# A change to a kernel

A Trainium2 kernel in Tile. Each change is traced through the code before it is run; then its result is given, and at the end why.

## The inputs

From the reference program:

~~~python
D_MODEL = 2048
BATCH = 1
SEQ = 256
DEPTH = 2
GRID_W = 64
N_MIXERS = 2
HEAD_DIM = 128
A_HEADS = 16
A_KV_HEADS = 4
ROPE_THETA = 10000.0
A_Q_BLOCK = 128
A_QKV_WIDTH = (A_HEADS + 2 * A_KV_HEADS) * HEAD_DIM
B_GROUPS = ((128, 1), (512, 4), (2048, 16))
B_HEADS_PER_GROUP = 8
B_Q_BLOCK = 64
B_WIDTH = len(B_GROUPS) * B_HEADS_PER_GROUP * HEAD_DIM
B_QKV_WIDTH = 3 * B_WIDTH
REL_BUCKETS = 32
REL_MAX_DISTANCE = 1024
D_FF = 5632
CONV_WIDTH = 3
EPS = 1e-6
NEG_INF = -1e30
N_A_LAYERS = (DEPTH + 1) // 2
N_B_LAYERS = DEPTH // 2
kernel_name = "hybrid_axial_gqa_dilated_convffn_encoder"
_drawn_inputs = setup_inputs
def setup_inputs(seed: int = 0) -> dict:
    key = jax.random.key(seed)
    ks = jax.random.split(key, 16)
    f32 = jnp.float32
    nrm = lambda k, shape, sc: jax.random.normal(k, shape, f32) * sc
    return {
        "x": jax.random.normal(ks[0], (BATCH, SEQ, D_MODEL), f32),
        "a_w_qkv": nrm(ks[1], (N_A_LAYERS, D_MODEL, A_QKV_WIDTH), D_MODEL ** -0.5),
        "a_w_o": nrm(ks[2], (N_A_LAYERS, A_HEADS * HEAD_DIM, D_MODEL), (A_HEADS * HEAD_DIM) ** -0.5),
        "a_q_gain": 1.0 + nrm(ks[3], (N_A_LAYERS, HEAD_DIM), 0.02),
        "a_k_gain": 1.0 + nrm(ks[4], (N_A_LAYERS, HEAD_DIM), 0.02),
        "b_w_qkv": nrm(ks[5], (N_B_LAYERS, D_MODEL, B_QKV_WIDTH), D_MODEL ** -0.5),
        "b_w_o": nrm(ks[6], (N_B_LAYERS, B_WIDTH, D_MODEL), B_WIDTH ** -0.5),
        "rel_bias": nrm(ks[7], (REL_BUCKETS, len(B_GROUPS) * B_HEADS_PER_GROUP), 0.5),
        "mix_norm": 1.0 + nrm(ks[8], (DEPTH, D_MODEL), 0.02),
        "ffn_norm": 1.0 + nrm(ks[9], (DEPTH, D_MODEL), 0.02),
        "w_up": nrm(ks[10], (DEPTH, D_MODEL, 2 * D_FF), D_MODEL ** -0.5),
        "conv_w": nrm(ks[11], (DEPTH, CONV_WIDTH, 2 * D_FF), CONV_WIDTH ** -0.5),
        "conv_b": nrm(ks[12], (DEPTH, 2 * D_FF), 0.01),
        "w_down": nrm(ks[13], (DEPTH, D_FF, D_MODEL), D_FF ** -0.5),
        "final_norm": 1.0 + nrm(ks[14], (D_MODEL,), 0.02),
    }
def setup_inputs(seed=0):
    import zlib
    import numpy as np
    out = dict(_drawn_inputs(seed))
    spreads = {}
    factors = {'a_q_gain': 8.0,
     'a_k_gain': 8.0,
     'mix_norm': 8.0,
     'conv_b': 5.507,
     'final_norm': 21.625,
     'ffn_norm': 4.929,
     'rel_bias': 3.565}
    for name, (base, spread) in spreads.items():
        noise = np.random.default_rng([zlib.crc32(name.encode()), seed]).standard_normal(out[name].shape)
        drawn = base * np.exp(spread * noise) if base else spread * noise
        out[name] = __import__('jax').numpy.asarray(drawn.astype(out[name].dtype))
    for name, factor in factors.items():
        out[name] = (out[name] * factor).astype(out[name].dtype)
    return out
~~~

## The kernel

This version passes the check below. Parts that the changes do not touch are left out, as marked.

~~~python
from contextlib import ExitStack
import concourse.bass as bass
import concourse.tile as tile
from concourse import mybir
from concourse._compat import with_exitstack
F32 = mybir.dt.float32
F32R = mybir.dt.float32r
AF = mybir.ActivationFunctionType
ALU = mybir.AluOpType
AX = mybir.AxisListType
P = 128
D = 2048
NT = 256
NKT = D // P
EPS = 1e-6
NPAIR = 11
NROW = 32 * NPAIR
HALVES = ((0, 6), (6, 11))
SCALE = 128.0 ** -0.5
NRAW, NHL = 4, 4
AHEAD = 60
NWARM = 11
QC = [(q, c) for q in range(4) for c in range(4)]
BY_POOL, BY_ACT, BY_DVE = QC[:7], QC[7:13], QC[13:]
@with_exitstack
def tile_encoder(ctx: ExitStack, tc: tile.TileContext, x, xT, w_a, w_ao, q_gain, k_gain, w_b, w_bo,
                 rel_bias, gains, w_up, conv, w_down, final_norm, rope, ident_c, onehot, out):
    nc = tc.nc
    PS = bass.MemoryType.PSUM
    cpool = ctx.enter_context(tc.tile_pool(name="cpool", bufs=1))
    hpool = ctx.enter_context(tc.tile_pool(name="hpool", bufs=1))
    spool = ctx.enter_context(tc.tile_pool(name="spool", bufs=1))
    small = ctx.enter_context(tc.tile_pool(name="small", bufs=2))
    accp = ctx.enter_context(tc.tile_pool(name="accp", bufs=4, space=PS))
    psp = ctx.enter_context(tc.tile_pool(name="psp", bufs=4, space=PS))
    dpool = ctx.enter_context(tc.tile_pool(name="dpool", bufs=1, space=bass.MemoryType.DRAM))
    ident = cpool.tile([P, P], F32, name="ident")
    gain = cpool.tile([P, 4, NKT], F32, name="gain")
    nhalf = cpool.tile([P, 8], F32, name="nhalf")
    act0 = cpool.tile([P, 8], F32, name="act0")
# ... lines 41 to 44 left out
    h = hpool.tile([P, 2, D], F32, name="h")
    uid = [0]
    def nm(s):
        uid[0] += 1
        return f"{s}_{uid[0]}"
    def ps_tile():
        return psp.tile([P, 512], F32, tag="ps", name=nm("ps"))
    turn = [0]
    def copy(o, i):
        turn[0] ^= 1
        if turn[0]:
            nc.scalar.activation(o, i, AF.Copy)
        else:
            nc.vector.tensor_copy(o, i)
    pending, spare, beside = [], [], []
    def start(gen):
        if next(gen, StopIteration) is not StopIteration:
            pending.append(gen)
    def step(mid=False):
        if mid:
            beside[:] = [g for g in beside if next(g, StopIteration) is not StopIteration]
            return
        while pending:
            if next(pending[0], StopIteration) is not StopIteration:
                return
            pending.pop(0)
        if spare and next(spare[0], StopIteration) is StopIteration:
            spare.pop(0)
    def drain(keep=0):
        while len(pending) > keep or beside:
            step(True)
            if len(pending) > keep:
                step()
    def feed(accs, lhs, kg, wap, first, last, by_m=False, pieces=1, mid=None, begun=()):
        raws, w = [], 2048 // pieces
        for i in range(max(pieces, 2)):
            if pieces < 4 or i % 2 == 0:
                raws.append(spool.tile([P, 2, 512], F32, tag="raw", name=nm("raw"), bufs=NRAW))
# ... lines 83 to 86 left out
            if mid is not None:
                mid(i)
        def mms(order):
            for m, kt in order:
                (wh, wl), j = hls[kt // 2], kt % 2
                xh, xl = lhs[4 * kg + kt][:2]
                st, sp = first and kt == 0 and m not in begun, last and kt == 3
                c = slice(m * P, (m + 1) * P)
                nc.tensor.matmul(accs[m], xh[:, c], wh[:, j, :], start=st, stop=False)
                nc.tensor.matmul(accs[m], xh[:, c], wl[:, j, :], start=False, stop=False)
                nc.tensor.matmul(accs[m], xl[:, c], wh[:, j, :], start=False, stop=sp)
        hls = []
        for s in range(2):
            wh = spool.tile([P, 2, 512], F32R, tag="wh", name=nm("wh"), bufs=NHL)
            wl = spool.tile([P, 2, 512], F32R, tag="wl", name=nm("wl"), bufs=NHL)
# ... lines 102 to 114 left out
    def new_acc():
        return [accp.tile([P, 512], F32, tag="acc", name=nm("acc")) for _ in range(2)]
    def project(w, n, lhs, kgs, by_m=False):
        accs = new_acc()
        for i, kg in enumerate(kgs):
            end = i == len(kgs) - 1
            feed(accs, lhs, kg, w[n, kg], i == 0, end, by_m and end)
        return accs
    def project_last(w, n, lhs, kgs, first_done, last_done):
        accs = new_acc()
        for i, kg in enumerate(kgs[:-2]):
            feed(accs, lhs, kg, w[n, kg], i == 0, False)
        tail = []
        for kg in kgs[-2:]:
            hls = []
            for i in range(2):
                raw, wh, wl = (spool.tile([P, 2, 512], dt, tag=t, name=nm(t), bufs=b)
                               for t, dt, b in (("raw", F32, NRAW), ("wh", F32R, NHL), ("wl", F32R, NHL)))
                nc.sync.dma_start(raw.rearrange("p a c -> p (a c)"), w[n, kg][:, i * 1024:(i + 1) * 1024])
                with tc.high_priority(offset=AHEAD):
                    nc.scalar.activation(wh, raw, AF.Copy)
                    nc.vector.tensor_tensor(wl, raw, wh.bitcast(F32), ALU.subtract)
                hls.append((wh, wl))
            tail.append((kg, hls))
        def mms(o, m, cols, kg, hls, first, last):
            for kt in range(4):
                (wh, wl), j = hls[kt // 2], kt % 2
                xh, xl = lhs[4 * kg + kt][:2]
                c = slice(m * P, (m + 1) * P)
                nc.tensor.matmul(o, xh[:, c], wh[:, j, cols], start=first and kt == 0, stop=False)
                nc.tensor.matmul(o, xh[:, c], wl[:, j, cols], start=False, stop=False)
                nc.tensor.matmul(o, xl[:, c], wh[:, j, cols], start=False, stop=last and kt == 3)
        for i, (kg, hls) in enumerate(tail):
            mms(accs[0], 0, slice(0, 512), kg, hls, False, i == 1)
        first_done(accs[0])
        mms(accs[1], 1, slice(0, 512), *tail[0], False, True)
        parts = []
        for a in range(2):
            o = ps_tile()[:, :NT]
            mms(o, 1, slice(a * NT, (a + 1) * NT), *tail[1], True, True)
            parts.append(o)
        last_done(accs[1], parts)
    def project2(w, n0, n1, lhs, kgs, late, first_done, hook=None, cuts=()):
        a0, a1 = new_acc(), new_acc()
        cuts = (0, *cuts, len(kgs) - late, len(kgs))
        for c0, c1 in zip(cuts, cuts[1:]):
            part, end = range(c0, c1), c1 == len(kgs)
            if end:
                drain()
            for accs, n in ((a0, n0), (a1, n1)):
                for i in part:
                    kg = kgs[i]
                    mid = hook and hook(n == n0, kg)
                    feed(accs, lhs, kg, w[n, kg], i == 0, i == len(kgs) - 1,
                         pieces=4 if hook and i < 2 else 2 if hook else 1, mid=mid)
                if end and n == n0:
                    first_done(a0)
        return a1
    def split_in_order(hi, lo, src):
        tc.keep_in_program_order(nc.scalar.activation(hi, src, AF.Copy))
        tc.keep_in_program_order(nc.vector.tensor_tensor(lo, src, hi.bitcast(F32), ALU.subtract))
    def split(hi, lo, src):
        if lo is None:
            copy(hi, src)
            return
        nc.scalar.activation(hi, src, AF.Copy)
        nc.vector.tensor_tensor(lo, src, hi.bitcast(F32), ALU.subtract)
    def split_scaled(hi, lo, src, sc):
        nc.scalar.activation(hi, src, AF.Copy, scale=sc)
        if lo is None:
            return
        nc.vector.scalar_tensor_tensor(lo, src, sc, hi.bitcast(F32), ALU.mult, ALU.subtract)
    def mm3(o, lhsT, rhs, ls, rs, start, stop):
        (lh, ll), (rh, rl) = lhsT, rhs
        if ll is None:
            nc.tensor.matmul(o, lh[ls], rh[rs], start=start, stop=stop)
            return
        nc.tensor.matmul(o, lh[ls], rh[rs], start=start, stop=False)
        nc.tensor.matmul(o, lh[ls], rl[rs], start=False, stop=False)
        nc.tensor.matmul(o, ll[ls], rh[rs], start=False, stop=stop)
    def pair_tile(pool, shape, tag, bufs=1, whole=False):
        if whole:
            return pool.tile(shape, F32, tag=tag + "h", name=nm(tag), bufs=bufs), None
        return tuple(pool.tile(shape, F32R, tag=tag + c, name=nm(tag + c), bufs=bufs) for c in "hl")
    def new_hT(kt):
        t = hpool.tile([P, 2 * NT], F32R, tag=f"x{kt}", name=nm("xh"))
        return t[:, :NT], t[:, NT:], t
    def pair_slot(kt, shape, dt=F32, name="pr"):
        return hpool.tile(shape, dt, tag=f"a{kt // 2}", name=nm(name))
    def new_slots(kts):
        slots = {}
        for kt in kts[::2]:
            t = pair_slot(kt, [P, 4, NT], F32R, "a")
            for j in range(2):
                slots[kt + j] = t[:, 2 * j], t[:, 2 * j + 1]
        return slots
    def sumsq_cols(ss, n, junk):
        for m in range(2):
            nc.scalar.activation(junk(), h[:, m, n * 512:(n + 1) * 512], AF.Square,
                                 accum_out=ss[:, m, n:n + 1])
    def quad_tile(pool, tag, bufs=1):
        return pool.tile([P, 4, 8, 32], F32, tag=tag, name=nm("quad"), bufs=bufs)
    def wide_tile(pool, tag, bufs=1):
        return pool.tile([P, 8, P], F32, tag=tag, name=nm("wide"), bufs=bufs)
    def quad_T(quad, at, src):
        nc.vector.transpose(quad[:, :, at, :], src.rearrange("p (x c t) -> p c x t", c=4, t=32))
    def quad_move(o, quad, qcs=QC):
        for q, c in qcs:
            nc.gpsimd.tensor_copy(o[32 * c:32 * c + 32, :, 32 * q:32 * q + 32],
                                  quad[32 * q:32 * q + 32, c])
    def block_T(o, s, b, g):
        rows, cols = slice(32 * g, 32 * g + 32), slice(32 * b, 32 * b + 32)
        nc.vector.transpose(o[cols].rearrange("p a (m t) -> p a m t", m=2)[:, :, :, rows],
                            s[rows].rearrange("p m (a c) -> p a m c", c=P)[:, :, :, cols])
    next_space = [None]
    def late_transpose(hT, n, g, pool, tag):
        def put(kt, src):
            hT[kt] = new_hT(kt)
            split_scaled(*hT[kt][:2], src, gain[:, g, kt:kt + 1])
        yield
        if n < 3:
            t = pool.tile([P, 4, NT], F32, tag=tag, name=nm("tT"), bufs=1)
# ... lines 237 to 263 left out
    def rsqrt_mean(dst, ss, n, eps=EPS):
        w = ss.shape[-1]
        ms = small.tile([P, w], F32, tag="ms", name=nm("ms"))
        nc.vector.tensor_scalar(ms, ss, 1.0 / n, eps, op0=ALU.mult, op1=ALU.add)
        nc.gpsimd.tensor_tensor(dst, ms, nhalf[:, :w], ALU.pow)
    warm = spool.tile([P, 2, 512], F32R, tag="wl", name="warm", bufs=NHL)
    nc.vector.memset(warm[:, 0, :].bitcast(F32), 0.0)
    wps = ps_tile()
    for _ in range(NWARM):
        nc.tensor.matmul(wps, warm[:, 0, :P], warm[:, 0, :], start=True, stop=True)
    def finish_rstd(ss):
        tot = small.tile([P, 2], F32, tag="tot", name=nm("tot"))
        nc.vector.tensor_reduce(tot, ss, axis=AX.X, op=ALU.add)
        rstd = small.tile([P, 2], F32, tag="rstd", name=nm("rstd"))
        rsqrt_mean(rstd, tot, D)
        return rstd
    def add_residual(accs, n):
        for m in range(2):
            hs = h[:, m, n * 512:(n + 1) * 512]
            nc.vector.tensor_tensor(hs, accs[m], hs, ALU.add)
    def new_ss():
        return small.tile([P, 2, 4], F32, tag="ss", name=nm("ss"))
    def junk_of(pool):
        return lambda: pool.tile([P, 512], F32, tag="junk", name=nm("junk"))
    def load_taps(l):
        cr = spool.tile([P, 3, P], F32, tag="cr", name=nm("cr"), bufs=1)
        cw = spool.tile([P, NROW], F32, tag="cw", name=nm("cw"), bufs=1)
# ... lines 291 to 293 left out
        def turn():
            yield
            t = ps_tile()
            for a in range(3):
                w = min(P, NROW - a * P)
                nc.tensor.transpose(t[:, a * P:a * P + w], cr[:w, a, :], ident[:w, :w])
            nc.vector.tensor_copy(cw, t[:, :NROW])
        return cw, turn()
    def evac_scaled(pool, accs, rstd, bufs=2):
        o = pool.tile([P, 2, 512], F32, tag="stg", name=nm("stg"), bufs=bufs)
        for m in range(2):
            nc.scalar.activation(o[:, m, :], accs[m], AF.Copy, scale=rstd[:, m:m + 1])
        return o
    def ffn(l, hT, ss_in, cw, g_next, last, side=None):
        with tc.tile_pool(name=nm("fpool"), bufs=1) as fp:
            junk = junk_of(fp)
            next_space[0] = fp, ("quad", 2), ("cv", 1)
            drain(1)
            step()
            rstd = finish_rstd(ss_in)
            part = small.tile([P, 2], F32, tag="part", name=nm("part"), bufs=1)
            hTn, ss = {}, new_ss()
            fins = []
            def fin(c0, c1):
                return fins[c0 // 512][:, c0 % 512:(c1 - 1) % 512 + 1]
            def load_fin():
                for n in range(4):
                    fins.append(hpool.tile([P, 512], F32, tag=f"x{n}", name=nm("fin")))
                    nc.gpsimd.dma_start(fins[n], final_norm[n * 512:(n + 1) * 512].partition_broadcast(P))
            def tap(n, j, i):
                k = 16 * n + 4 * (0, 2, 1, 3)[i] + j
                return cw[:, k:k + 1]
            us = [fp.tile([P, 4, 2, 129], F32, name=nm("u")) for _ in range(3)]
            for u in us:
                nc.gpsimd.memset(u[:, :, 0, P:], 0.0)
            def halves(v):
                return v.rearrange("p (m t) -> p m t", m=2)
            def conv(blk):
# ... lines 332 to 338 left out
                for j in range(4):
                    cj = halves(c[:, j])
                    for i, o in ((0, 0), (2, 1)):
                        nc.vector.scalar_tensor_tensor(cj, halves(flat[:, j, o:o + NT])[:, ::-1], tap(n, j, i), cj,
                                                       ALU.mult, ALU.add)
                    if j == 1:
                        yield
            def turned(s, u):
                quad = quad_tile(fp, "quad", 2)
                for m in range(2):
                    quad_T(quad, slice(m, 8, 2), s[:, m])
                for q, c in QC:
                    nc.gpsimd.tensor_copy(u[32 * c:32 * c + 32, :, :, 32 * q:32 * q + 32],
                                          quad[32 * q:32 * q + 32, c].rearrange("p (j m) t -> p j m t", m=2))
            def gate_gen(accs, blk, value):
                s = evac_scaled(fp, accs, rstd, 1)
                yield
                if value is None:
                    turned(s, blk[1])
                    return
                yield from product(value)
                with tc.issue_after(value[4].pop()):
                    turned(s, blk[1])
            def product(value):
                n, u, cv, cg, made, _, _ = value
                yield from conv((n, u, cv))
                made.append(nc.gpsimd.tensor_tensor(cv, cg, cv, ALU.mult).ins)
            def value_gen(accs, blk, gate, last):
                s = evac_scaled(fp, accs, rstd, 1)
                yield
                turned(s, blk[1])
                for _ in range(1 if last else 4):
                    yield
                yield from conv(gate)
                nc.scalar.activation(gate[2], gate[2], AF.Silu)
                if last is not None:
                    yield
                    yield from act_split(last)
            def act_split(value):
                slots, k0 = value[5:]
                cv = value[2]
                if k0 // 4 in fast:
                    slots[-1 - k0 // 4] = combined(cv, k0)
                    yield
                    return
                for j in range(4):
                    hi, lo = slots[k0 + j]
                    tc.keep_in_program_order(nc.scalar.activation(hi, cv[:, j, :], AF.Copy))
                    nc.vector.tensor_tensor(lo, cv[:, j, :], hi.bitcast(F32), ALU.subtract)
                    if j == 1:
                        yield
            def combined(cv, k0):
                v = cv.rearrange("p (b j) (m t) -> p b j m t", b=2, m=2)
                st = fp.tile([P, 4, 2, P], F32, tag="sum", name=nm("st"), bufs=3)
                a11, a21, a12, a22 = v[:, 0, :, 0], v[:, 0, :, 1], v[:, 1, :, 0], v[:, 1, :, 1]
                for o, x, y in ((0, a21, a22), (2, a21, a11), (1, a11, st[:, 0]), (3, a12, st[:, 1])):
                    nc.vector.tensor_tensor(st[:, o], x, y, ALU.subtract)
                own = [pair_slot(k0 + 2 * i, [P, 4, 2, P], F32R, "s") for i in range(2)]
                sx = fp.tile([P, 6, 2, P], F32R, tag="sx", name=nm("sx"), bufs=2)
                hA, lA, hB, lB = sx[:, 0:2], sx[:, 2:4], sx[:, 4], sx[:, 5]
                split_in_order(*own, st)
                split_in_order(hA, lA, v[:, :, :, 0])
                split_in_order(hB, lB, a22)
                pick = {1: (hA[:, 0], lA[:, 0]), 2: (hA[:, 1], lA[:, 1]), 4: (hB, lB)}
                for q, i in ((5, 0), (6, 1), (7, 2), (3, 3)):
                    pick[q] = own[0][:, i], own[1][:, i]
                return pick
            def fast_unit(acc, pick, wap0, wap1, begun, first, end):
                def load(wap, i):
                    r = spool.tile([P, 2, 512], F32, tag="raw", name=nm("raw"), bufs=NRAW)
                    nc.sync.dma_start(r.rearrange("p a c -> p (a c)"), wap[:, i * 1024:(i + 1) * 1024])
                    return r
                def new_sum():
                    return fp.tile([P, 2, 512], F32, tag="sum", name=nm("sum"), bufs=3)
                b11, b12, b22, b21 = load(wap0, 0), load(wap1, 0), load(wap1, 1), load(wap0, 1)
                with tc.high_priority(offset=2 * AHEAD):
                    t1 = new_sum()
                    nc.gpsimd.tensor_tensor(t1, b11, b12, ALU.add)
                    nc.vector.tensor_tensor(b12, b12, b22, ALU.add)
                    t2 = new_sum()
                    nc.vector.tensor_tensor(t2, b11, b12, ALU.add)
                    t4 = new_sum()
                    nc.gpsimd.tensor_tensor(t4, t2, b21, ALU.add)
                for i, (q, r) in enumerate(((1, b11), (2, b21), (5, t1), (3, b22), (7, b12), (6, t2), (4, t4))):
                    wh = spool.tile([P, 2, 512], F32R, tag="wh", name=nm("wh"), bufs=NHL)
                    wl = spool.tile([P, 2, 512], F32R, tag="wl", name=nm("wl"), bufs=NHL)
                    with tc.high_priority(offset=AHEAD):
                        nc.scalar.activation(wh, r, AF.Copy)
                        nc.vector.tensor_tensor(wl, r, wh.bitcast(F32), ALU.subtract)
                    xh, xl = pick[q]
                    for j in range(2):
                        st = q not in begun and j == 0
                        sp = q in end and j == 1
                        nc.tensor.matmul(acc[q], xh[:, j], wh[:, j], start=st, stop=False)
                        nc.tensor.matmul(acc[q], xh[:, j], wl[:, j], start=False, stop=False)
                        nc.tensor.matmul(acc[q], xl[:, j], wh[:, j], start=False, stop=sp)
                    begun.add(q)
                    step(i % 2 == 0)
            def fold(acc, n0, n1):
                def hs(m, n):
                    return h[:, m, n * 512:(n + 1) * 512]
                tt, pool = nc.vector.tensor_tensor, nc.gpsimd.tensor_tensor
                one, two = (fp.tile([P, 2, 512], F32, tag="quad", name=nm("fold"), bufs=2) for _ in range(2))
                a, v, w, c = one[:, 0], one[:, 1], two[:, 0], two[:, 1]
                nc.scalar.activation(a, acc[1], AF.Copy)
                tt(v, acc[6], a, ALU.subtract)
                pool(hs(0, n0), hs(0, n0), a, ALU.add)
                tt(w, acc[7], v, ALU.add)
                tt(c, acc[5], v, ALU.add)
                pool(hs(0, n1), hs(0, n1), c, ALU.add)
                tt(v, acc[5], w, ALU.add)
                pool(hs(1, n0), hs(1, n0), w, ALU.subtract)
                pool(hs(1, n1), hs(1, n1), v, ALU.add)
            def fast_accs():
                (a2, a4), (a3, a8) = new_acc(), new_acc()
                acc = {q: ps_tile() for q in (1, 5, 6, 7)}
                acc.update({2: a2, 3: a3, 4: a4, 8: a8})
                return acc
            def pair(wd, ns, lhs, order, done):
                acc, begun = fast_accs(), set()
                sides = [acc[2], acc[4]], [acc[3], acc[8]]
                fasts = [kg for kg, side in order if side is None]
                for i, (kg, side) in enumerate(order):
                    if kg == order[-1][0] and not any(k == kg for k, _ in order[:i]):
                        drain()
                    if side is None:
                        fast_unit(acc, lhs[-1 - kg], wd[ns[0], kg], wd[ns[1], kg], begun, kg == fasts[0],
                                  (1, 5, 6, 7) if kg == fasts[-1] else ())
                        if kg == fasts[-1]:
                            fold(acc, *ns)
                        continue
                    mine = ((2, 4), (3, 8))[side]
                    end = not any(s == side for _, s in order[i + 1:])
                    feed(sides[side], lhs, kg, wd[ns[side], kg], not begun.issuperset(mine), end,
                         begun=[m for m in range(2) if mine[m] in begun])
                    begun.update(mine)
                    if end:
                        done(sides[side], ns[side])
            def flush(value):
                yield
                yield from product(value)
                yield
                yield
                yield from act_split(value)
            def next_u():
                us.append(us.pop(0))
                return us[0]
            kgs = list(range(4))
            fast = (0, 2)
            for hf, (p0, p1) in enumerate(HALVES):
                slots = {}
                last_value = None
                for p in range(p0, p1):
                    k0 = 4 * (p - p0)
                    slots.update(new_slots(range(k0, k0 + 4)))
                    cg = fp.tile([P, 4, NT], F32, tag="cg", name=nm("cg"))
                    cv = fp.tile([P, 4, NT], F32, tag="cv", name=nm("cv"))
                    gate, value = (p, next_u(), cg), (NPAIR + p, next_u(), cv, cg, [], slots, k0)
                    def gate_done(accs, gate=gate, last_value=last_value):
                        start(gate_gen(accs, gate, last_value))
                    if p == 0:
                        va = project2(w_up[l], 0, NPAIR, hT, kgs, 1, gate_done)
                    else:
                        gate_done(project(w_up[l], p, hT, kgs))
                        va = project(w_up[l], NPAIR + p, hT, kgs)
                    start(value_gen(va, value, gate, last_value))
                    last_value = value
                    if p == 1 and side is not None:
                        spare.append(side(fp))
                start(flush(last_value))
                def done(accs, n):
                    if hf == 1 and last:
                        for m in range(2):
                            cols = slice(n * 512, (n + 1) * 512)
                            hs = h[:, m, cols]
                            nc.vector.tensor_tensor(hs, accs[m], hs, ALU.add)
                            nc.scalar.activation(junk(), hs, AF.Square, accum_out=ss[:, m, n:n + 1])
                            nc.gpsimd.tensor_tensor(hs, hs, fin(n * 512, (n + 1) * 512), ALU.mult)
                        if n == 2:
                            nc.vector.tensor_reduce(part, ss[:, :, :3], axis=AX.X, op=ALU.add)
                            nc.vector.tensor_scalar(part, part, 1.0 / D, EPS, op0=ALU.mult, op1=ALU.add)
                        return
                    add_residual(accs, n)
                    if hf == 1:
                        sumsq_cols(ss, n, junk)
                        start(late_transpose(hTn, n, g_next, fp, "cg"))
                def square_into(hs, sc):
                    nc.vector.scalar_tensor_tensor(junk()[:, :hs.shape[-1]], hs, 1.0, hs, ALU.mult, ALU.mult,
                                                   accum_out=sc)
                def root(sc, base):
                    ms = small.tile([P, 1], F32, tag="ms", name=nm("ms"))
                    nc.vector.tensor_scalar(ms, sc, 1.0 / D, base, op0=ALU.mult, op1=ALU.add)
                    r = small.tile([P, 1], F32, tag="rstd", name=nm("rstd"))
                    nc.gpsimd.tensor_tensor(r, ms, nhalf[:, :1], ALU.pow)
                    return r
                outv = out.rearrange("(p m) c -> m p c", m=2)
                def put(m, c0, c1, how, r):
                    hs = h[:, m, c0:c1]
                    if how == "fin":
                        nc.vector.scalar_tensor_tensor(hs, hs, r, fin(c0, c1), ALU.mult, ALU.mult)
                    elif how == "act":
                        nc.scalar.activation(hs, hs, AF.Copy, scale=r)
                    else:
                        nc.vector.tensor_scalar(hs, hs, r, None, op0=ALU.mult)
                def send(m, c0, c1, eng):
                    eng.dma_start(outv[m, :, c0:c1], h[:, m, c0:c1])
                def first_out(acc):
                    hs = h[:, 0, 1536:]
                    nc.vector.tensor_tensor(hs, acc, hs, ALU.add)
                    square_into(hs, ss[:, 0, 3:4])
                    r = root(ss[:, 0, 3:4], part[:, 0:1])
                    put(0, 1536, 2048, "fin", r)
                    put(0, 0, 1024, "act", r)
                    put(0, 1024, 1536, "act", r)
                    send(0, 0, 1024, nc.sync)
                    send(0, 1024, 2048, nc.sync)
                def last_out(acc, parts):
                    hs = h[:, 1, 1536:]
                    nc.vector.tensor_tensor(hs, acc, hs, ALU.add)
                    s2 = small.tile([P, 2], F32, tag="s2", name=nm("s2"), bufs=1)
                    ha, hb = hs[:, :NT], hs[:, NT:]
                    nc.vector.tensor_tensor(ha, parts[0], ha, ALU.add)
                    square_into(ha, s2[:, 0:1])
                    base = small.tile([P, 1], F32, tag="base", name=nm("base"), bufs=1)
                    nc.vector.tensor_scalar(base, s2[:, 0:1], 1.0 / D, part[:, 1:2], op0=ALU.mult, op1=ALU.add)
                    nc.gpsimd.tensor_tensor(ha, ha, fin(1536, 1536 + NT), ALU.mult)
                    nc.vector.tensor_tensor(hb, parts[1], hb, ALU.add)
                    square_into(hb, s2[:, 1:2])
                    r = root(s2[:, 1:2], base)
# ... lines 568 to 574 left out
                    send(1, 1536, 2048, nc.sync)
                np_ = p1 - p0
                wd = w_down[l][:, p0:p1]
                if last and hf == 1:
                    load_fin()
                for n0, n1 in ((0, 1), (2, 3)):
                    if last and hf == 1 and n0 == 2:
                        acc, begun = {q: ps_tile() for q in (1, 5, 6, 7)}, set()
                        (acc[2], acc[4]), (acc[3], _) = new_acc(), new_acc()
                        for kg in fast:
                            fast_unit(acc, slots[-1 - kg], wd[n0, kg], wd[n1, kg], begun, kg == fast[0],
                                      range(1, 8) if kg == fast[-1] else ())
                        fold(acc, n0, n1)
                        for q, m, n in ((2, 0, n0), (3, 0, n1), (4, 1, n0)):
                            hs = h[:, m, n * 512:(n + 1) * 512]
                            nc.vector.tensor_tensor(hs, acc[q], hs, ALU.add)
                        rest = [kg for kg in range(np_) if kg not in fast]
                        done(project(wd, n0, slots, rest), n0)
                        project_last(wd, n1, slots, rest, first_out, last_out)
                    else:
                        rest = [kg for kg in range(np_) if kg not in fast]
                        order = [(rest[0], 0), (rest[0], 1)]
                        if hf == 1 and n0 == 2:
                            order.pop()
                        for i, kg in enumerate(rest[1:]):
                            if i < len(fast):
                                order.append((fast[i], None))
                            order.append((kg, 0))
                            if hf == 0 or n0 == 0:
                                order.append((kg, 1))
                        if hf == 1 and n0 == 2:
                            order += [(kg, 1) for kg in rest]
                        pair(wd, (n0, n1), slots, order, done)
            assert not spare
        return hTn, ss
    def out_proj(w, slots, kgs, late, g_next, junk, pool, tag, cuts=()):
        hTn, ss = {}, new_ss()
        def done(accs, n):
            add_residual(accs, n)
            sumsq_cols(ss, n, junk)
            start(late_transpose(hTn, n, g_next, pool, tag))
        done(project2(w, 0, 1, slots, kgs, late, lambda a: done(a, 0), None, cuts), 1)
        for n in (2, 3):
            done(project(w, n, slots, kgs), n)
        return hTn, ss
    def evac_split(pool, accs, rstd, whole=None):
        hi, lo = pair_tile(pool, [P, 2, 512], "v") if whole is None else (whole, None)
        for m in range(2):
            split_scaled(hi[:, m, :], lo if lo is None else lo[:, m, :], accs[m], rstd[:, m:m + 1])
        return hi, lo
    def heads_T(o, s):
# ... lines 626 to 637 left out
    def heads_T_dve(o, s, pool, tag):
        hi, lo = o
        t = hi if lo is None else pool.tile([P, 4, NT], F32, tag=tag, name=nm("tT"))
        for b in range(4):
            if b:
                yield
            for g in range(4):
                block_T(t, s, b, g)
        if lo is not None:
            split(hi, lo, t)
    def mixer_a():
        with tc.tile_pool(name="apool", bufs=1) as ap:
# ... lines 650 to 652 left out
            rp = ap.tile([P, 2, 2, P], F32, tag="pTh", name="rp", bufs=4)
            gbs = ap.tile([P, 4, P], F32, tag="pTl", name="gbs", bufs=4)
            tabs = {}
            rstd = []
            def tables():
                nc.sync.dma_start(rp, rope)
                for i, (nme, g) in enumerate((("k", k_gain), ("q", q_gain))):
                    gb = gbs[:, i, :]
                    nc.sync.dma_start(gb, g.partition_broadcast(P))
                    ct = ap.tile([P, 2, P], F32, name="ct_" + nme)
                    st = ap.tile([P, 2, P], F32, name="st_" + nme)
# ... lines 664 to 671 left out
            def load_xT(n):
                xt = ap.tile([P, 4, NT], F32, tag=("qTh", "qTl", "vh", "vl")[n], name=nm("xt"))
                def load(j0, j1):
                    nc.sync.dma_start(xt[:, j0:j1, :], xT[:, 4 * n + j0:4 * n + j1, :])
                def prep(j):
                    kt = 4 * n + j
                    hT[kt] = new_hT(kt)
                    split_scaled(*hT[kt][:2], xt[:, j, :], gain[:, 0, kt:kt + 1])
# ... lines 680 to 685 left out
                def mid(i):
                    if i < 3:
                        load(i + 1, i + 2)
                    prep(i)
                return mid
            def load_x(n):
                nc.sync.dma_start(h[:, :, n * 512:(n + 1) * 512],
                                  x[:, n * 512:(n + 1) * 512].rearrange("(p m) c -> p m c", m=2))
                sumsq_cols(ss_in, n, junk)
            def hook(first_block, kg):
                if first_block and kg < 3:
                    return load_xT(kg)
                elif first_block:
                    load_x(2)
                    load_x(3)
                    rstd.append(finish_rstd(ss_in))
                elif kg == 0:
                    load_xT(3)
                elif kg == 1:
                    load_x(0)
                    tables()
                elif kg == 2:
                    load_x(1)
            def qk_post(accs, which, keep, scale=1.0, spread=False):
                s = evac_scaled(ap, accs, rstd[0], 1)
                ct, st = tabs[which]
                ssq = small.tile([P, 8], F32, tag="ssq", name=nm("ssq"))
                r = small.tile([P, 8], F32, tag="rqk", name=nm("rqk"), bufs=3)
                ro = ap.tile([P, 2, 512], F32, tag="ro", name=nm("ro"))
                t2 = ap.tile([P, 2, 512], F32, tag="t2", name=nm("t2"))
                sq = None if spread else pair_slot(16, [P, 2, 512], name="sq")
                for m in range(2):
                    if not spread:
                        nc.scalar.activation(sq[:, m, :], accs[m], AF.Square, scale=rstd[0][:, m:m + 1])
                    else:
                        for a in range(4):
                            nc.scalar.activation(junk()[:, :P], accs[m][:, a * P:(a + 1) * P], AF.Square,
# ... lines 723 to 732 left out
                yield
                with tc.high_priority(offset=AHEAD if which == "q" else 0):
                    nc.vector.tensor_tensor(ro, ro, t2, ALU.add)
                if not spread:
                    nc.vector.tensor_reduce(ssq, sq.rearrange("p m (a c) -> p (m a) c", a=4), axis=AX.X, op=ALU.add)
                rsqrt_mean(r, ssq, P * scale * scale, EPS / (scale * scale))
                keep.extend((ro, r))
            slots = {}
            kT = pair_tile(ap, [P, 4, NT], "kT")
            def k_gen(accs):
                keep = []
                yield from qk_post(accs, "k", keep)
                ro, rk = keep
                yield
                for m in range(2):
                    kv = ro[:, m, :].rearrange("p (a c) -> p a c", a=4)
                    nc.vector.tensor_tensor(kv, kv, rk[:, 4 * m:4 * m + 4, None].to_broadcast([P, 4, P]),
                                            ALU.mult)
                yield
                yield from heads_T_dve(kT, ro, ap, "t2")
# ... lines 753 to 756 left out
            def attend(g, accs):
                keep = []
                yield from qk_post(accs, "q", keep, SCALE, g > 0)
                ro, rq = keep
                rqv = rq.rearrange("p (m a) -> p m a", m=2)
                qT = pair_tile(ap, [P, 4, NT], "qT")
                yield
                beside.append(weigh(g, ro, rq, rqv, qT))
            def weigh(g, ro, rq, rqv, qT):
                prs = []
                for _ in heads_T(qT, ro):
                    pass
                for i in range(4):
# ... lines 770 to 774 left out
                    mx = small.tile([P, 2], F32, tag="mx", name=nm("mx"), bufs=3)
# ... lines 776 to 778 left out
                    if i % 2 == 0:
                        both = pair_slot(4 * g + i, [P, 4, NT])
                    pr = both[:, i % 2 * 2:i % 2 * 2 + 2]
                    l = small.tile([P, 2], F32, tag="l", name=nm("l"), bufs=3)
                    for m in range(2):
# ... lines 784 to 787 left out
                    if (g, i) in ((3, 2), (3, 3)):
                        for m in range(2):
                            nc.scalar.activation(pr[:, m, :], pr[:, m, :], AF.Copy, scale=l[:, m:m + 1])
                    else:
                        nc.gpsimd.tensor_tensor(pr, pr, l[:, :, None].to_broadcast([P, 2, NT]), ALU.mult)
                    prs.append(pr)
                    if i % 2:
                        how = by_transfer if g < 3 else by_copies if i == 1 else by_identity
                        gen = how(g, i - 1, prs[i - 1:])
                        next(gen)
                        beside.append(gen)
            def times_v(g, i, pTs):
                at = 4 * g + i
# ... lines 801 to 803 left out
                slots.update(new_slots((at, at + 1)))
                for j, pT in enumerate((first, second)):
                    yield
                    ot = ps_tile()[:, :NT]
# ... lines 808 to 812 left out
            def new_pT():
                return pair_tile(ap, [P, 4, P], "pT", 4)
            def turn_pair(i, prs):
                quad = pair_slot(16 + i, [P, 4, 8, 32], name="quad")
                for j in range(2):
                    yield
                    quad_T(quad, slice(4 * j, 4 * j + 4), prs[j].rearrange("p m c -> p (m c)"))
                return quad
            def by_transfer(g, i, prs):
                quad = yield from turn_pair(i, prs)
                there = dpool.tile([P, 4, 256], F32, tag="there", name=nm("there"), bufs=3)
                nc.gpsimd.dma_start(there, quad.rearrange("p c x t -> p c (x t)"))
                soon = (g, i) == (2, 2)
                yield
                if not soon:
                    yield
                o = pair_slot(20 + i, [P, 4, 8, 32], name="wide")
# ... lines 830 to 835 left out
                def pTs():
                    for j in range(2):
                        pT = new_pT()
                        split_in_order(*(t.rearrange("p x (q t) -> p q x t", q=4) for t in pT),
                                       o[:, :, 4 * j:4 * j + 4, :])
                        yield pT
                yield from times_v(g, i, pTs())
            def by_copies(g, i, prs):
                quad = yield from turn_pair(i, prs)
                o = pair_slot(20 + i, [P, 8, P], name="wide")
                quad_move(o, quad)
                for _ in range(3):
                    yield
                def pTs():
                    for j in range(2):
                        pT = new_pT()
                        split_in_order(*pT, o[:, 4 * j:4 * j + 4])
                        yield pT
                yield from times_v(g, i, pTs())
            def by_identity(g, i, prs):
                def pTs():
                    for j in range(2):
                        t = ps_tile().rearrange("p (x c) -> p x c", c=P)
                        for m in range(2):
                            for kt in range(2):
                                nc.tensor.transpose(t[:, 2 * m + kt, :], prs[j][:, m, kt * P:(kt + 1) * P], ident)
                        pT = new_pT()
                        split(*pT, t)
                        yield pT
# ... lines 865 to 870 left out
    scr = dpool.tile([24, 1024], F32, name="scr")
    def bias_lines(lp):
        oc, oh, ln = (lp.tile([P, 1024], dt, tag="sum", name=nm(t), bufs=3)
                      for t, dt in (("oc", F32), ("oh", F32R), ("ln", F32)))
        nc.gpsimd.dma_start(oc, onehot)
        rb = lp.tile([P, 24], F32, name="rb")
# ... lines 877 to 880 left out
        rh, rl = (lp.tile([P, 24], F32R, name=t) for t in ("rh", "rl"))
# ... lines 882 to 892 left out
    def mixer_b(hT, ss_in):
        with tc.tile_pool(name="bpool", bufs=1) as bp:
# ... lines 895 to 901 left out
            btg = [bp.tile([P, 4, P], F32, name=f"btg{g}") for g in range(2)]
            def lines(first, start):
                return bass.AP(tensor=scr.tensor, offset=scr.offset + first * 1024 + start - (P - 1),
                               ap=[[1, P], [1024, 4], [1, P]])
            def biases(hf, g):
                if g == 0:
                    bt0 = bp.tile([P, 4, 2, NT], F32, tag="bt0", name=nm("bt0"))
                    for m in range(2):
                        for b in range(2):
                            rho, sig = divmod(255 + b - m, 2)
                            nc.gpsimd.dma_start(bt0[:, :, m, b * P:(b + 1) * P],
                                                lines(4 * hf, 1023 - sig * 256 - rho))
                    return [bt0[:, i].rearrange("p m (b c) -> p m b c", b=2)[:, :, :, ::-1] for i in range(4)]
                bt = btg[g - 1]
                nc.gpsimd.dma_start(bt, lines(8 * g + 4 * hf, 1023 - 256 * (g + 1) - 127))
                return [bt[:, None, i, ::-1].to_broadcast([P, 2, P]) for i in range(4)]
            cw, turn = load_taps(1)
            allp = slice(None)
            for hf in range(2):
                nmx = small.tile([P, 3, 8], F32, tag="nmx", name=nm("nmx"))
                lsum = small.tile([P, 3, 8], F32, tag="lsum", name=nm("lsum"))
                nmv = nmx.rearrange("p g (m a) -> p g m a", m=2)
                probs = []
                e = small.tile([P, 3, 8], F32, tag="e", name=nm("e"))
                def k_gen(accs, kT):
                    ks = evac_scaled(bp, accs, rstd)
                    yield
                    yield
                    yield from heads_T_dve(kT, ks, bp, "vl")
                def s_gen(g, accs, kT, bts, nmx=nmx, lsum=lsum, nmv=nmv, probs=probs, e=e):
# ... lines 932 to 936 left out
                    W = NT if g == 0 else P
                    for i in range(4):
# ... lines 939 to 944 left out
                        lg = bp.tile([P, 2, NT], F32, tag="lg", name=nm("lg"), bufs=2)
# ... lines 946 to 966 left out
                    mn = small.tile([P, 8], F32, tag="mn", name=nm("mn"))
# ... lines 968 to 976 left out
                vs = {}
                def value_stage(hf=hf, probs=probs, e=e, vs=vs):
                    turned, pTs, outs = {}, {}, {}
                    def turn_heads(quad, n, heads, first):
# ... lines 981 to 993 left out
                    def place(quad, n):
                        o = wide_tile(bp, ("kTh", "kTl", "qTh", "qTl")[n])
                        quad_move(o, quad)
                        if n < 2:
                            for i in range(2):
                                turned[0, 2 * n + i] = o[:, 4 * i:4 * i + 4].rearrange("p x c -> p (x c)")
                        else:
                            for i in range(4):
                                turned[n - 1, i] = o[:, 2 * i:2 * i + 2].rearrange("p x c -> p (x c)")
                    def new_quad():
                        return quad_tile(bp, "stg", 2)
                    def round_head(i):
                        pTs[i] = hi, lo = pair_tile(bp, [P, 2 * NT], "pT", 2)
                        src = turned.pop((0, i))
                        tc.keep_in_program_order(nc.scalar.activation(hi, src, AF.Copy))
                        nc.vector.tensor_tensor(lo, src, hi.bitcast(F32), ALU.subtract)
# ... lines 1010 to 1064 left out
                v12 = bp.tile([P, 2, 2, 512], F32, tag="bt0", name=nm("v12"))
# ... lines 1066 to 1075 left out
def _bucket(rel):
    import numpy as np
    nb, exact = 16, 8
    n = np.abs(rel)
    nf = np.maximum(n, 1).astype(np.float32)
    big = exact + (np.log(nf / np.float32(exact)) / np.float32(np.log(1024 / exact))
                   * np.float32(nb - exact)).astype(np.int32)
    big = np.minimum(big, nb - 1)
    return np.where(rel > 0, nb, 0) + np.where(n < exact, n, big)
# ... lines 1085 to 1105 left out
def _pack(w):
    k, n = w.shape
    return w.reshape(k // 512, 4, P, n // 512, 512).transpose(3, 0, 2, 1, 4).reshape(n // 512, k // 512, P, 2048)
def kernel(**inputs):
# ... lines 1110 to 1140 left out
    for name, v in ins:
        v = np.ascontiguousarray(v)
        arrays[f"in_{name}_dram"] = v
        args.append(nc.dram_tensor(f"in_{name}_dram", v.shape, mybir.dt.from_np(v.dtype), kind="ExternalInput").ap())
    args.append(nc.dram_tensor("out_0_dram", (NT, D), F32, kind="ExternalOutput").ap())
# ... lines 1146 to 1150 left out
~~~

## The check

Each version is built for the chip and then run in the instruction-level simulator with its race detector on. The run must end, and the outputs must be finite and agree with the reference within bounds. A version can fail by a data race, a semaphore race, a deadlock, NaN or inf, wrong values, a read of memory that it has not written, or a refusal by the build. The simulator fills memory that was never written with NaN and refuses most reads of bytes that still belong to an earlier tile. Tile gives a tile its slot at its first write; tiles of one tag take their slots in the order in which the code first writes them, while other ready work may be reordered; a deadlock over slots is found when the kernel is built. The race detector takes semaphore waits and drains, with what follows from them, as order. Queue order serves between TensorE's matmuls and transposes, except in the row-tile case below; on another engine it does not order a compute instruction's write after an earlier compute instruction's read, whatever the distance. It also counts as data races, when nothing orders them, two engines on one PSUM bank and 32-partition quadrant, reads included; two matmuls from different row tiles of one tiling mode into one bank and quadrant; and two Pool instructions in which different Q7 cores both read or both write the same 16 partitions, the cores being counted from each operand's start partition. A wait on an engine's compute instruction covers its earlier compute instructions. Most reads of SBUF or PSUM bytes last written under another tensor's name are refused, padding included.

## Change 1, to the kernel above

~~~diff
--- before.py
+++ after.py
@@ -379,6 +379,7 @@
                 cv = value[2]
                 if k0 // 4 in fast:
                     slots[-1 - k0 // 4] = combined(cv, k0)
+                    ready.add(k0 // 4)
                     yield
                     return
                 for j in range(4):
@@ -387,6 +388,7 @@
                     nc.vector.tensor_tensor(lo, cv[:, j, :], hi.bitcast(F32), ALU.subtract)
                     if j == 1:
                         yield
+                ready.add(k0 // 4)
             def combined(cv, k0):
                 v = cv.rearrange("p (b j) (m t) -> p b j m t", b=2, m=2)
                 st = fp.tile([P, 4, 2, P], F32, tag="sum", name=nm("st"), bufs=3)
@@ -459,8 +461,10 @@
                 sides = [acc[2], acc[4]], [acc[3], acc[8]]
                 fasts = [kg for kg, side in order if side is None]
                 for i, (kg, side) in enumerate(order):
-                    if kg == order[-1][0] and not any(k == kg for k, _ in order[:i]):
+                    if kg == order[-1][0] and kg not in ready:
                         drain()
+                    while kg not in ready:
+                        step()
                     if side is None:
                         fast_unit(acc, lhs[-1 - kg], wd[ns[0], kg], wd[ns[1], kg], begun, kg == fasts[0],
                                   (1, 5, 6, 7) if kg == fasts[-1] else ())
@@ -484,9 +488,10 @@
                 us.append(us.pop(0))
                 return us[0]
             kgs = list(range(4))
-            fast = (0, 2)
+            fast, ready = (0, 2), set()
             for hf, (p0, p1) in enumerate(HALVES):
                 slots = {}
+                ready.clear()
                 last_value = None
                 for p in range(p0, p1):
                     k0 = 4 * (p - p0)
@@ -593,17 +598,14 @@
                         project_last(wd, n1, slots, rest, first_out, last_out)
                     else:
                         rest = [kg for kg in range(np_) if kg not in fast]
-                        order = [(rest[0], 0), (rest[0], 1)]
-                        if hf == 1 and n0 == 2:
-                            order.pop()
-                        for i, kg in enumerate(rest[1:]):
-                            if i < len(fast):
-                                order.append((fast[i], None))
-                            order.append((kg, 0))
-                            if hf == 0 or n0 == 0:
-                                order.append((kg, 1))
-                        if hf == 1 and n0 == 2:
-                            order += [(kg, 1) for kg in rest]
+                        both = {kg: [(kg, 0), (kg, 1)] for kg in rest}
+                        f0, f1 = ([(kg, None)] for kg in fast)
+                        if n0 == 0:
+                            order = both[1] + f0 + both[3] + (both[4] if np_ > 5 else []) + f1 + both[np_ - 1]
+                        elif hf == 0:
+                            order = f0 + both[1] + f1 + both[3] + both[4] + both[5]
+                        else:
+                            order = [(1, 0)] + f0 + [(3, 0)] + f1 + [(4, 0), (1, 1), (3, 1), (4, 1)]
                         pair(wd, (n0, n1), slots, order, done)
             assert not spare
         return hTn, ss
~~~

### Trace

1. The hunks in order.
- `act_split`: `ready.add(k0 // 4)` after `combined`, and again after the four splits.
- `pair`: the condition of `drain()` becomes `kg not in ready`, and `while kg not in ready: step()` is added.
- Setup: `fast, ready = (0, 2), set()`, with `ready.clear()` at the top of each half.
- `order` is rebuilt from `both`, `f0` and `f1`. No shape, pool, tag or DMA address changes. What moves is the trace order of matmuls on acc banks 1 to 8, the `raw`/`sum`/`wh`/`wl` rotations, and generator steps.

2. Orders by hand. First half: np_=6, rest=[1,3,4,5]. For n0=0 the old order was 1,1,f0,3,3,f1,4,4,5,5 and the new one is 1,1,f0,3,3,4,4,f1,5,5. For n0=2 the old order was the same as for n0=0; the new one is f0,1,1,f1,3,3,4,4,5,5. Second half: np_=5, rest=[1,3,4]. For n0=0, `both[4] if np_ > 5 else []` is empty and `both[np_ - 1]` is `both[4]`, giving 1,1,f0,3,3,f1,4,4 as before. For n0=2 (not last), the result is (1,0),f0,(3,0),f1,(4,0),(1,1),(3,1),(4,1), again as before. So only the first half's orders differ. Every kg occurs once per side and each fast kg once, so no product is lost or doubled. Keys 1, 3, 4 and np_-1 exist in both halves.

3. Start flags when `f0` comes first. `begun` is empty, so `st = q not in begun and j == 0` starts 1,2,5,3,7,6,4, each on its first matmul. Then (1,0) has mine=(2,4), all in `begun`, so first is False and both accumulate. (1,1) has mine=(3,8): 8 is missing, so first is True and `begun=[0]`; `m not in begun` keeps acc[3] accumulating and starts acc[8]. Each acc is a [P,512] F32 tile, one whole 2 KiB bank. The Trainium skill's PSUM page says `first_mm` clears the whole bank in the quadrants written; no two accumulators share a bank, so no partial sum is cleared.

4. Ends and `fold`. `fasts` is [0, 2] in every order. Unit 0 passes `kg == fasts[0]`, and unit 2 passes (1,5,6,7) as ends, after which `fold` reads 1, 5, 6, 7 only. Banks 2, 4 and 3, 8 end at (5,0) and (5,1), after f1 in both first-half orders. Stops and reads agree.

5. Can the added loop hang the build? `while kg not in ready: step()` needs a pending generator that adds kg. Value p is split by `value_gen` of p+1 through `yield from act_split(last)`, or by `flush(last_value)` for the last p. Each is passed to `start` before `pair` is called. In the first half kgs 0 to 4 come through p=1..5 and kg 5 through flush; in the second half kgs 0 to 3 come through p=7..10 and kg 4 through flush. `step` advances the head of `pending` each call, so the loop ends.

6. Does `ready` mean written? For a plain kg the add follows all four splits. For a fast kg it follows `slots[-1 - k0 // 4] = combined(cv, k0)`, and `combined` traces its splits before returning. So both `lhs[-1 - kg]` and `lhs[4 * kg + kt]` are traced as written before reading. Moving kg 4 ahead of f1 gives it fewer steps beforehand; the guard covers that.

7. Stale entries across halves? `ready.clear()` runs at the start of the second half. In the first half kg 5 comes last: either it is absent and `drain()` empties the queue, or `flush` has added it, and flush ends in the same `next`. Flush is the last entry in a FIFO, so no first-half generator adds later.

8. The skipped drain. For n0=2 all kgs are ready, so `drain()` never runs there. In the first half nothing is pending by then, because `flush` has ended and `done` only starts transposes when `hf == 1`. In the second half of the non-last layer, `late_transpose` 0 and 1 were formerly forced out before (4,0). Now they advance by steps only: feed (4,1), (1,0), (3,0), two fast units with three non-mid steps each (i=1,3,5), then four more feeds before `fp` closes. The transpose's yields and the feed's steps are in left-out lines. At least six steps precede the old drain point, so they probably finish. This stays a residual risk.

9. The last layer's second half: n0=0 goes through `pair`, then `project` reads `slots` without a guard. `pair` had every kg in `ready`, including 4, so those reads follow the splits.

10. PSUM slots when the n0=2 pair opens with f0. New acc[1],[5],[6],[7] need `ps` slots that the previous `fold` frees; that fold was traced before (5,0). New acc[2],[3],[4] need `acc` slots, freed by `done` on (2,4) at (5,0) and (3,8) at (5,1). All those matmuls are traced earlier, and their residual adds wait on nothing in the new pair. First-write order is 2,3,4,8 instead of 2,4,3,8; four slots serve four tiles either way. No cycle arises.

11. `raw`, `sum`, `wh`, `wl`. A unit takes four `raw` slots of NRAW=4, and its three `sum` tiles fill bufs=3. f1 now lies nearer the next f0, with (5,0) and (5,1) between. Every earlier user is consumed by splits and matmuls traced before, so slots free in order. `high_priority` raises the sums, but tiles of one tag keep code order.

12. The spare generator. `spare.append(side(fp))` may be `bias_lines`, which uses three `sum` tiles in the same pool and perhaps a `ps` bank. If it were stepped between f0 and f1, four `ps` banks would be held until `fold`, f1 would need `sum` slots, and a cycle would be conceivable. The window now opens two feeds earlier in n0=2 and is two feeds wider in n0=0. `step` reaches `spare` whenever `pending` empties, which can already happen from p=1 on through the first half's projections. `bias_lines` is partly left out and the call of `ffn` is unseen, so this is not guessed at. `assert not spare` likewise keeps all of the second half's steps.

13. Races. No access gains a new engine. PSUM reads by `fold` and `done` touch banks whose order Tile tracks, and `h` columns written by `fold` on Pool and by `add_residual` on Vector overlap as tracked tile accesses. The fp32 sum is only reordered.

14. Weighing. No certain fault appears. Two possible ones remain, both resting on unseen lines: the spare generator meeting the f0 to f1 window (deadlock), and transposes left pending past `fp`. The riskiest new access is the first-half n0=2 fast unit starting banks 2, 3 and 4 ahead of the feeds, closed by `m not in begun`. The forecast is a pass.

Verdict before the run: it passes the check (chance of passing: 80 in 100).

### Result

The version passed the check.

## Why change 1 passed

A near version read memory that it had not written, or went out of bounds:

~~~text
RuntimeError: Attempt to read data for sbuf tensor a_1303_6956 (id: 1189) accessed memory that's potentially conflicting with
  - a_735_3738 (line 203, id: 665)
~~~

From that version to this one:

~~~diff
--- before.py
+++ after.py
@@ -380,4 +380,5 @@
                 if k0 // 4 in fast:
                     slots[-1 - k0 // 4] = combined(cv, k0)
+                    ready.add(k0 // 4)
                     yield
                     return
@@ -388,4 +389,5 @@
                     if j == 1:
                         yield
+                ready.add(k0 // 4)
             def combined(cv, k0):
                 v = cv.rearrange("p (b j) (m t) -> p b j m t", b=2, m=2)
@@ -460,6 +462,8 @@
                 fasts = [kg for kg, side in order if side is None]
                 for i, (kg, side) in enumerate(order):
-                    if kg == order[-1][0] and not any(k == kg for k, _ in order[:i]):
+                    if kg == order[-1][0] and kg not in ready:
                         drain()
+                    while kg not in ready:
+                        step()
                     if side is None:
                         fast_unit(acc, lhs[-1 - kg], wd[ns[0], kg], wd[ns[1], kg], begun, kg == fasts[0],
@@ -485,7 +489,8 @@
                 return us[0]
             kgs = list(range(4))
-            fast = (0, 2)
+            fast, ready = (0, 2), set()
             for hf, (p0, p1) in enumerate(HALVES):
                 slots = {}
+                ready.clear()
                 last_value = None
                 for p in range(p0, p1):
@@ -597,5 +602,5 @@
                         f0, f1 = ([(kg, None)] for kg in fast)
                         if n0 == 0:
-                            order = both[1] + both[3] + f0 + (both[4] if np_ > 5 else []) + f1 + both[np_ - 1]
+                            order = both[1] + f0 + both[3] + (both[4] if np_ > 5 else []) + f1 + both[np_ - 1]
                         elif hf == 0:
                             order = f0 + both[1] + f1 + both[3] + both[4] + both[5]
~~~

The easiest place to break is a plain matmul that reads `xh, xl = lhs[4 * kg + kt][:2]` before `act_split` has written that slot. `new_slots` creates the slot early; the split is traced only when `step()` advances a pending `value_gen` or `flush`. The first half's kg 4 now comes before `f1`, so fewer steps precede it.

`while kg not in ready: step()` keeps it right, because `ready.add(k0 // 4)` stands after the last split of the group. The reads are therefore traced after the writes, and Tile orders them.

The near version lacked `ready` and its loop, and ran `both[1] + both[3] + f0`, with its `drain()` only before the last kg. Its message has a tile named `a`, the name `new_slots` gives, read while its bytes still belonged to an older `a` tile. That is a slot read before its split; likely kg 3, pulled ahead of `f0`, though kg 4 also moved in the first half and the message does not name the group. In the kernel before the change `f0` and its steps stood before kg 3, and `f1` before kg 4.

The deciding rule, most reads of bytes that still belong to an earlier tile are refused, is in the check's text, and the message shows one such read. This version both adds the guard and moves `f0` back; either one alone is not run.

On a chip. No chip run of this version is shown, and a pass in the simulator leaves that open.

The trace in hindsight. Step 6 covers it: `ready` follows the splits. Steps 5 and 7 support it by showing that the loop ends and no entry is stale. Recounted: the first half's n0=0 has four feeds between `f0` and `f1`, formerly two, and the second half's orders are unchanged.

Step 14 names the banks as riskiest; the near run points to the slot read of step 6. Step 8 guessed at the yields of `late_transpose` and the steps of `feed`, and step 12 at `bias_lines`, all in left-out lines. The pass settles both doubts for the simulator: no deadlock came from the spare generator and no fault from skipping `drain()`.

To carry over. When matmul groups are reordered against generators that trace their operands' writes, check for each group moved earlier that something forces its write to be traced before its read, instead of relying on the number of steps in between.
